# A change to a kernel

A Trainium2 kernel in Tile for eight cores. Each change is traced through the code before it is run; then its result is given, and at the end why.

## The inputs

From the reference program:

~~~python
D_MODEL = 1024
BATCH = 1
SEQ = 1024
DEPTH = 1
CHUNK = 64
Q_BLOCK = 128
HEAD_DIM = 64
FOX_HEADS = 8
SB_HEADS = 8
FOX_WIDTH = FOX_HEADS * HEAD_DIM
SB_WIDTH = SB_HEADS * HEAD_DIM
MIX_WIDTH = FOX_WIDTH + SB_WIDTH
IN_SPLITS = (FOX_WIDTH, FOX_WIDTH, FOX_WIDTH, FOX_WIDTH, FOX_HEADS,
             SB_WIDTH, SB_WIDTH, SB_WIDTH, SB_WIDTH)
IN_WIDTH = 4 * FOX_WIDTH + FOX_HEADS + 4 * SB_WIDTH
DEEPNORM_ALPHA = (2.0 * DEPTH) ** 0.25
DEEPNORM_BETA = (8.0 * DEPTH) ** -0.25
LN_EPS = 1e-5
kernel_name = "hybrid_fox_stickbreaking_deepnorm_adaln"
_drawn_inputs = setup_float32
def setup_float32(seed: int = 0) -> dict:
    key = jax.random.key(0)
    ks = jax.random.split(key, 16)
    x = jax.random.normal(ks[0], (BATCH, SEQ, D_MODEL), jnp.float32)
    c = jax.random.normal(ks[1], (BATCH, D_MODEL), jnp.float32)
    w_ada = jax.random.normal(ks[2], (DEPTH, D_MODEL, 3 * D_MODEL), jnp.float32) * (0.5 * D_MODEL ** -0.5)
    b_ada = 0.02 * jax.random.normal(ks[3], (DEPTH, 3 * D_MODEL), jnp.float32)
    col_scale = []
    for idx, w in enumerate(IN_SPLITS):
        is_value = idx in (2, 6)
        col_scale.append(jnp.full((w,), DEEPNORM_BETA if is_value else 1.0, jnp.float32))
    col_scale = jnp.concatenate(col_scale)
    w_in = jax.random.normal(ks[4], (DEPTH, D_MODEL, IN_WIDTH), jnp.float32) * (D_MODEL ** -0.5) * col_scale
    b_f = 2.0 + 0.5 * jax.random.normal(ks[5], (DEPTH, FOX_HEADS), jnp.float32)
    w_out = jax.random.normal(ks[6], (DEPTH, MIX_WIDTH, D_MODEL), jnp.float32) * (MIX_WIDTH ** -0.5) * DEEPNORM_BETA
    ln_g = 1.0 + 0.02 * jax.random.normal(ks[7], (DEPTH, D_MODEL), jnp.float32)
    ln_b = 0.02 * jax.random.normal(ks[8], (DEPTH, D_MODEL), jnp.float32)
    return {"x": x, "c": c, "w_ada": w_ada, "b_ada": b_ada, "w_in": w_in, "b_f": b_f,
            "w_out": w_out, "ln_g": ln_g, "ln_b": ln_b}
def setup_float32(seed=0):
    import zlib
    import numpy as np
    out = dict(_drawn_inputs(seed))
    spreads = {}
    factors = {'b_ada': 8.0, 'b_f': 64.0, 'ln_g': 8.19, 'ln_b': 8.56}
    for name, (base, spread) in spreads.items():
        noise = np.random.default_rng([zlib.crc32(name.encode()), seed]).standard_normal(out[name].shape)
        drawn = base * np.exp(spread * noise) if base else spread * noise
        out[name] = __import__('jax').numpy.asarray(drawn.astype(out[name].dtype))
    for name, factor in factors.items():
        out[name] = (out[name] * factor).astype(out[name].dtype)
    return out
def setup_inputs():
    return {k: jnp.asarray(v).astype(jnp.bfloat16) for k, v in setup_float32(0).items()}
~~~

## The kernel

This version passes the check below. Lines that stand in the diff are not repeated here, as marked.

~~~python
import contextlib
from concourse import mybir
import concourse.bass as bass
from concourse import dve_ops
from concourse.masks import make_identity
F32 = mybir.dt.float32
BF = mybir.dt.bfloat16
AF = mybir.ActivationFunctionType
ALU = mybir.AluOpType
ALPHA = 2.0 ** 0.25
EPS = 1e-5
NEG = -1e30
GROUPS = [list(range(8))]
PIECES = [(0, 512), (512, 768), (768, 1024)]
def input_shard_spec():
    cores = ("core_a", "core_b", "hbm")
    return {"c": (None, cores), "w_ada": (None, cores, None)}
def kernel(tc, ins, outs):
    nc = tc.nc
    ET = mybir.EngineType
# ... lines 21 to 27 stand in the diff
        _body(tc, nc, ins, outs[0], pid, sb, pa, pb, pc, es)
def _body(tc, nc, ins, out, pid, sb, pa, pb, pc, es):
    x, c, w_ada, b_ada = ins["x"], ins["c"], ins["w_ada"], ins["b_ada"]
    w_in, b_f, w_out = ins["w_in"], ins["b_f"], ins["w_out"]
    ln_g, ln_b = ins["ln_g"], ins["ln_b"]
    V, A, G, PE, SP = nc.vector, nc.scalar, nc.gpsimd, nc.tensor, nc.sync
# ... lines 34 to 40 stand in the diff
        return pc.tile([128, 512], dt, name=name, tag="C")
    def after(ins_, on):
        tc.add_manual_dep(ins_.ins, on.ins.name,
                          mybir.DependencyInfo(mybir.DependencyClass.Sync, mybir.DependencyReason.DATA), reason="queue order")
    def mm(out_, lhsT, rhs, start, stop=True, skip=False, **kw):
        return PE.matmul(out_, lhsT=lhsT, rhs=rhs, start=start, stop=stop, skip_group_check=skip, **kw)
    ccol = T([128, 1], BF, "ccol")
    A.dma_start(out=ccol[:], in_=c[0:1, :].rearrange("o p -> p o"))
    bada = T([24, 128], BF, "bada")
    A.dma_start(out=bada[:], in_=b_ada[0].rearrange("(t p) -> t p", p=128))
    xm = T([128, 1024], BF, "xm")
    for i in range(2):
        SP.dma_start(out=xm[:, i * 512:(i + 1) * 512], in_=x[0, bass.ds(pid * 128, 128), i * 512:(i + 1) * 512])
    wa = T([128, 3072], BF, "wa")
    SP.dma_start(out=wa[:, 0:2048], in_=w_ada[0, :, 0:2048])
    W = T([128, 8, 513], BF, "W")
    goff = {0: (0, 2056), 1: (512, 2568), 2: (1536, 3592), 3: (1024, 3080)}
    def loadw(g):
        return [SP.dma_start(
            out=W[:, :, g * 128 + s * 64: g * 128 + (s + 1) * 64],
            in_=w_in[0, :, bass.ds(pid * 64 + goff[g][s], 64)].rearrange("(t p) c -> p t c", p=128)) for s in range(2)]
# ... lines 62 to 98 stand in the diff
    tpc = PC("tpc", BF)
    PE.transpose(tpc[:, 0:24], bada[:], idb[0:24, 0:24])
# ... lines 101 to 144 stand in the diff
    SP.dma_start(out=bfc[:], in_=b_f[0:1, bass.ds(pid, 1)].to_broadcast([128, 1]))
    SP.dma_start(out=wa[:, 2048:3072], in_=w_ada[0, :, 2048:3072])
    loadw(2)
    wo = T([128, 8, 1024], BF, "wo")
# ... lines 149 to 245 stand in the diff
    for b in range(3):
# ... lines 247 to 304 stand in the diff
    def gmm(h, ts):
        if ts[0] == 0:
            gp[h] = PC(f"gp{h}")
# ... lines 308 to 327 stand in the diff
            if zdiag:
                mm(zp[:, 0:128], idh[a][64:128, :], mh2[a][64:128, :], False, skip=True)
        Lt = T([128, n2], BF, f"L_{h}_{j}")
        L[(h, j)] = Lt
        A.activation(Lt[:], zp[:, 0:n2], AF.Softplus)
        s0 = -3.0e38 if kc == 0 else mcol[:, i, 0:1]
        V.custom_op(dve_ops.TENSOR_TENSOR_REDUCE_ADD_MAX, out=junk[kc][:, 0:n1], in0=sp[:, 0:n1], in1=nfb[:, kc * 512:kc * 512 + n1],
# ... lines 335 to 467 stand in the diff
        V.bn_aggr(mv2[:], st2[:])
# ... lines 469 to 478 stand in the diff
        V.tensor_scalar(ve[:], va[:], -1.0, EPS / (ALPHA * ALPHA), op0=ALU.mult, op1=ALU.add)
        rs2 = T([128, 1], F32, f"rs2{i}")
        G.tensor_tensor(rs2[:], ve[:], mh[:], op=ALU.pow)
        t1 = T([128, cw], F32, f"t1{i}")
# ... lines 483 to 522 stand in the diff
~~~

## The check

Each version is built for the chip and then run in the instruction-level simulator with its race detector on. The run must end, and the outputs must be finite and agree with the reference within bounds. A version can fail by a data race, a semaphore race, a deadlock, NaN or inf, wrong values, a read of memory that it has not written, or a refusal by the build. The simulator fills memory that was never written with NaN and refuses most reads of bytes that still belong to an earlier tile. Tile gives a tile its slot at its first write; tiles of one tag take their slots in the order in which the code first writes them, while other ready work may be reordered; a deadlock over slots is found when the kernel is built.

## Change 1, to the kernel above

~~~diff
--- before.py
+++ after.py
@@ -21,7 +21,7 @@
     pid = nc.sync.partition_id()
     with contextlib.ExitStack() as es:
         sb = es.enter_context(tc.sbuf_pool(name="sb", bufs=1))
-        pa = es.enter_context(tc.psum_pool(name="pa", bufs=4))
+        pa = es.enter_context(tc.psum_pool(name="pa", bufs=2))
         pb = es.enter_context(tc.psum_pool(name="pb", bufs=3))
         pc = es.enter_context(tc.psum_pool(name="pc", bufs=1))
         es.enter_context(tc.manual_schedule(engines={ET.PE, ET.Activation, ET.DVE, ET.SP, ET.Pool}))
@@ -34,7 +34,7 @@
     def T(shape, dt, name):
         return sb.tile(shape, dt, name=name)
     def PA(name, dt=F32):
-        return pa.tile([128, 512], dt, name=name, tag="A")
+        return pa.tile([128, 2, 512], dt, name=name, tag="A")
     def PB(name, dt=F32):
         return pb.tile([128, 512], dt, name=name, tag="B")
     def PC(name, dt=F32):
@@ -62,37 +62,33 @@
     loadw(3)
     SP.dma_start(out=W[:, :, 512:513], in_=w_in[0, :, bass.ds(pid + 2048, 1)].rearrange("(t p) c -> p t c", p=128))
     loadw(0)
+    pieces = []
+    for i, (a0, a1) in enumerate(PIECES):
+        R = (a1 - a0) // 8
+        nt = 128 // R
+        pieces.append(dict(i=i, a0=a0, a1=a1, w=a1 - a0, h=a0 // 512, nj=a1 // 128, R=R, nt=nt, cw=1024 // nt,
+                           Y=T([128, a1 - a0], BF, f"Y{i}"), ya=T([128, 8, R], BF, f"ya{i}"),
+                           gat=T([128, 8, 1024 // nt], BF, f"gat{i}")))
+    allcol = T([128, 8, 16], F32, "allcol")
+    allgate = T([128, 8, 8], F32, "allgate")
+    uT = [T([128, 8, 4, 128], BF, f"uT{h}") for h in range(2)]
+    bufs = [allcol, uT[0], uT[1], allgate] + [p["ya"] for p in pieces] + [p["gat"] for p in pieces]
     idb = T([128, 128], BF, "idb")
     G.memset(idb[:], 0.0)
     G.affine_select(idb[:], idb[:], pattern=[[-1, 128]], compare_op=ALU.not_equal, fill=1.0, base=0, channel_multiplier=1)
     mh = T([128, 1], F32, "mh")
     G.memset(mh[:], -0.5)
-    allcol = T([128, 8, 16], F32, "allcol")
-    allgate = T([128, 8, 8], F32, "allgate")
-    uT = [T([128, 8, 4, 128], BF, f"uT{h}") for h in range(2)]
-    cc = es.enter_context(contextlib.ExitStack())
-    cx = cc.enter_context(tc.collective(replica_groups=GROUPS, shared_outs=[allcol[:], uT[0][:], uT[1][:], allgate[:]], sems=4))
-    qf = T([128, 1024], BF, "qf")
-    kf = T([128, 1024], BF, "kf")
-    qs = T([128, 1024], BF, "qs")
-    ks = T([128, 1024], BF, "ks")
-    vf = T([128, 8, 64], BF, "vf")
-    vs = T([128, 8, 64], BF, "vs")
-    ML = T([128, 8, 128], BF, "ML")
+    cx = es.enter_context(tc.collective(replica_groups=GROUPS, shared_outs=[b_[:] for b_ in bufs], sems=len(bufs)))
+    def exchange(k, src, **pat):
+        n_ = cx.remote_dma_broadcast_einops(bufs[k][:] if k not in (1, 2) else bufs[k][:].rearrange("p r t s -> p r (t s)"),
+                                            src, remote_sem=cx.sems[k], **pat)
+        return lambda: cx.wait_inc(cx.sems[k], n_, acquire=[bufs[k][:]])
     wrm = T([128, 512], BF, "wrm")
     V.memset(wrm[:], 0.0)
-    V.memset(ML[:], 0.0)
-    V.memset(qf[64:128, :], 0.0)
-    V.memset(kf[64:128, :], 0.0)
-    V.memset(kf[96:98, :], 1.0)
-    V.memset(qs[0:64, :], 0.0)
-    V.memset(ks[0:64, :], 0.0)
-    ones64 = T([128, 64], BF, "ones64")
-    V.memset(ones64[:], 1.0)
-    ones1 = T([1, 128], BF, "ones1")
-    V.memset(ones1[:], 1.0)
-    selS = T([128, 8, 32], BF, "selS")
-    V.memset(selS[:], 1.0)
+    def warm(n, name):
+        d_ = PC(name)
+        for _ in range(n):
+            mm(d_[:], wrm[:, 0:128], wrm[:], True)
     th = T([128, 1], F32, "th")
     cs = T([128, 1], BF, "cs")
     A.activation(th[:], ccol[:], AF.Tanh, scale=0.5)
@@ -101,44 +97,41 @@
     V.scalar_tensor_tensor(cs[:], th[:], 1.0, ccol[:], op0=ALU.add, op1=ALU.mult)
     bT = T([128, 24], F32, "bT")
     V.tensor_copy(bT[:], tpc[:, 0:24])
-    def warm(n):
-        dump = PC(f"dump{n}")
-        for _ in range(n):
-            mm(dump[:], wrm[:, 0:128], wrm[:], True)
-    warm(2)
-    def rstd_of(var_ap, eps, name):
-        ve = T([128, 1], F32, name + "e")
-        rs = T([128, 1], F32, name + "r")
-        V.tensor_scalar(ve[:], var_ap, eps, None, op0=ALU.add)
-        G.tensor_tensor(rs[:], ve[:], mh[:], op=ALU.pow)
-        return rs
+    ones64 = T([128, 64], BF, "ones64")
+    G.memset(ones64[:], 1.0)
+    ones1 = T([1, 128], BF, "ones1")
+    G.memset(ones1[:], 1.0)
+    selS = T([128, 8, 32], BF, "selS")
+    G.memset(selS[:], 1.0)
     G.affine_select(selS[:], selS[:], pattern=[[1, 8], [-1, 32]], compare_op=ALU.is_gt, fill=0.0, base=0, channel_multiplier=0)
     st = T([128, 2, 6], F32, "st")
     mv = T([128, 2], F32, "mv")
     for i in range(2):
         V.bn_stats(st[:, i, :], xm[:, i * 512:(i + 1) * 512])
     V.bn_aggr(mv[:], st[:].rearrange("p a b -> p (a b)"))
-    rs1 = rstd_of(mv[:, 1:2], EPS, "rs1")
+    ve1 = T([128, 1], F32, "ve1")
+    rs1 = T([128, 1], F32, "rs1")
+    V.tensor_scalar(ve1[:], mv[:, 1:2], EPS, None, op0=ALU.add)
+    G.tensor_tensor(rs1[:], ve1[:], mh[:], op=ALU.pow)
+    pm = PC("pm")
+    for j in range(16):
+        mm(pm[:, j:j + 1], wa[:, j * 128:(j + 1) * 128], cs[:], True)
     nmr = T([128, 1], F32, "nmr")
     xn = T([128, 1024], BF, "xn")
     xnT = [T([128, 512], BF, f"xnT{h}") for h in range(2)]
     V.scalar_tensor_tensor(nmr[:], mv[:, 0:1], -1.0, rs1[:], op0=ALU.mult, op1=ALU.mult)
     A.activation(xn[:, 512:1024], xm[:, 512:1024], AF.Identity, bias=nmr[:, 0:1], scale=rs1[:, 0:1])
     V.tensor_scalar(xn[:, 0:512], xm[:, 0:512], mv[:, 0:1], rs1[:, 0:1], op0=ALU.subtract, op1=ALU.mult)
-    pm = PC("pm")
+    col = T([128, 24], F32, "col")
+    V.tensor_scalar(col[:, 0:16], pm[:, 0:16], 0.5, None, op0=ALU.mult)
+    rcv_col = exchange(0, col[:, 0:16], repeat="R p f -> S p R f")
+    rcv_u = []
     for h in range(2):
         tp = PB(f"tp{h}", BF)
         for t in range(4):
             PE.transpose(tp[:, t * 128:(t + 1) * 128], xn[:, (h * 4 + t) * 128:(h * 4 + t + 1) * 128], idb[:])
-        if h == 0:
-            for j in range(16):
-                mm(pm[:, j:j + 1], wa[:, j * 128:(j + 1) * 128], cs[:], True)
         last_ev = V.tensor_copy(xnT[h][:], tp[:])
-    col = T([128, 24], F32, "col")
-    V.tensor_scalar(col[:, 0:16], pm[:, 0:16], 0.5, None, op0=ALU.mult)
-    inc1 = cx.remote_dma_broadcast_einops(uT[0][:].rearrange("p r t s -> p r (t s)"), xnT[0][:], remote_sem=cx.sems[1], repeat="R p f -> S p R f")
-    inc = cx.remote_dma_broadcast_einops(allcol[:], col[:, 0:16], remote_sem=cx.sems[0], repeat="R p f -> S p R f")
-    inc2 = cx.remote_dma_broadcast_einops(uT[1][:].rearrange("p r t s -> p r (t s)"), xnT[1][:], remote_sem=cx.sems[2], repeat="R p f -> S p R f")
+        rcv_u.append(exchange(1 + h, xnT[h][:], repeat="R p f -> S p R f"))
     for ins_ in loadw(1):
         after(ins_, last_ev)
     bfc = T([128, 1], BF, "bfc")
@@ -149,97 +142,106 @@
     wv = w_out[0].rearrange("(s r d) c -> s d r c", s=2, d=64)
     for s in range(2):
         SP.dma_start(out=wo[s * 64:(s + 1) * 64, :, :], in_=wv[s])
-    xr, lng, lnb = [], {}, {}
-    for i, (q0, q1) in enumerate(PIECES):
-        R = (q1 - q0) // 8
-        nt = 128 // R
-        cw = 1024 // nt
-        t_ = T([128, cw], BF, f"xr{i}")
+    lng, lnb = {}, {}
+    for p in pieces:
+        i, R, nt, cw = p["i"], p["R"], p["nt"], p["cw"]
+        p["xr"] = T([128, cw], BF, f"xr{i}")
         for e in range(nt):
-            SP.dma_start(out=t_[e * R:(e + 1) * R, :], in_=x[0, bass.ds(pid * R + q0, R), e * cw:(e + 1) * cw])
-        xr.append(t_)
+            SP.dma_start(out=p["xr"][e * R:(e + 1) * R, :], in_=x[0, bass.ds(pid * R + p["a0"], R), e * cw:(e + 1) * cw])
         if R not in lng:
             lng[R] = T([128, cw], BF, f"lng{R}")
             lnb[R] = T([128, cw], BF, f"lnb{R}")
             for e in range(nt):
                 SP.dma_start(out=lng[R][e * R:(e + 1) * R, :], in_=ln_g[0:1, e * cw:(e + 1) * cw].to_broadcast([R, cw]))
                 SP.dma_start(out=lnb[R][e * R:(e + 1) * R, :], in_=ln_b[0:1, e * cw:(e + 1) * cw].to_broadcast([R, cw]))
-    G.affine_select(ks[0:32, :].rearrange("p (b k) -> p b k", b=8), ks[0:32, :].rearrange("p (b k) -> p b k", b=8),
-                    pattern=[[-1, 8], [0, 128]], compare_op=ALU.not_equal, fill=-1.0, base=0, channel_multiplier=1)
-    ctri = T([128, 128], F32, "ctri")
-    G.memset(ctri[:], 1.0)
-    G.affine_select(ctri[:], ctri[:], pattern=[[1, 128]], compare_op=ALU.is_ge, fill=0.0, base=0, channel_multiplier=-1)
-    onesf = T([128, 128], F32, "onesf")
-    G.memset(onesf[:], 1.0)
-    idh = [T([128, 128], BF, f"idh{a}") for a in range(2)]
-    mh2 = [T([128, 128], BF, f"mh2{a}") for a in range(2)]
-    for a in range(2):
-        G.memset(idh[a][:], 0.0)
-        G.memset(mh2[a][:], 0.0)
-        for s in range(2):
-            r = slice(s * 64, s * 64 + 64)
-            G.affine_select(idh[a][r, :], idh[a][r, :], pattern=[[-1, 128]], compare_op=ALU.not_equal, fill=1.0, base=a * 64, channel_multiplier=1)
-        G.affine_select(mh2[a][0:64, :], mh2[a][0:64, :], pattern=[[-1, 128]], compare_op=ALU.is_ge, fill=NEG, base=a * 64, channel_multiplier=1)
-        G.affine_select(mh2[a][64:128, :], mh2[a][64:128, :], pattern=[[1, 128]], compare_op=ALU.is_gt, fill=NEG, base=-a * 64, channel_multiplier=-1)
-    idn = T([128, 128], BF, "idn")
-    G.memset(idn[:], 0.0)
-    G.affine_select(idn[:], idn[:], pattern=[[-1, 128]], compare_op=ALU.not_equal, fill=-1.0, base=0, channel_multiplier=1)
-    mF = T([128, 128], BF, "mF")
-    mS = T([128, 128], BF, "mS")
-    G.memset(mF[:], 0.0)
-    G.memset(mS[:], 0.0)
-    G.affine_select(mF[:], mF[:], pattern=[[1, 128]], compare_op=ALU.is_ge, fill=NEG, base=0, channel_multiplier=-1)
-    G.affine_select(mS[:], mS[:], pattern=[[1, 128]], compare_op=ALU.is_gt, fill=NEG, base=0, channel_multiplier=-1)
-    ntri = T([128, 128], BF, "ntri")
-    G.memset(ntri[:], -1.0)
-    G.affine_select(ntri[:], ntri[:], pattern=[[-1, 128]], compare_op=ALU.is_ge, fill=0.0, base=0, channel_multiplier=1)
-    pairM = {}
-    for R in lng:
-        nt = 128 // R
-        pairM[R] = T([128, 128], F32, f"pairM{R}")
-        G.memset(pairM[R][:], 0.0)
-        for k in range(-(nt - 1), nt):
-            G.affine_select(pairM[R][:], pairM[R][:], pattern=[[-1, 128]], compare_op=ALU.not_equal, fill=1.0 / nt, base=k * R, channel_multiplier=1)
-    cx.wait_inc(cx.sems[0], inc, acquire=[allcol[:]])
-    cx.wait_inc(cx.sems[1], inc1, acquire=[uT[0][:]])
-    cx.wait_inc(cx.sems[2], inc2, acquire=[uT[1][:]])
+    rcv_col()
+    for r_ in rcv_u:
+        r_()
     msum = T([128, 16], F32, "msum")
     V.tensor_reduce(msum[:], allcol[:].rearrange("p r j -> p j r"), axis=mybir.AxisListType.X, op=ALU.add)
+    sc1 = T([128, 8], F32, "sc1")
+    V.scalar_tensor_tensor(sc1[:], msum[:, 8:16], 1.0, bT[:, 8:16], op0=ALU.add, op1=ALU.add)
     shT = T([128, 8], BF, "shT")
     V.tensor_tensor(shT[:], msum[:, 0:8], bT[:, 0:8], op=ALU.add)
-    sc1 = T([128, 8], F32, "sc1")
-    V.scalar_tensor_tensor(sc1[:], msum[:, 8:16], 1.0, bT[:, 8:16], op0=ALU.add, op1=ALU.add)
     Wm = T([128, 8, 513], BF, "Wm")
-    def scalew(lo, hi):
+    def scalew(eng, lo, hi):
         for t in range(8):
-            V.tensor_scalar(Wm[:, t, lo:hi], W[:, t, lo:hi], sc1[:, t:t + 1], None, op0=ALU.mult)
+            eng.tensor_scalar(Wm[:, t, lo:hi], W[:, t, lo:hi], sc1[:, t:t + 1], None, op0=ALU.mult)
     bias = T([128, 3], F32, "bias")
     def biasof(gk):
         bp = PC(f"bp{gk}")
         for t in range(8):
             mm(bp[:, 0:1], W[:, t, gk * 128:(gk + 1) * 128], shT[:, t:t + 1], t == 0, t == 7)
         V.tensor_copy(bias[:, gk:gk + 1], bp[:, 0:1])
-    warm(8)
+    warm(2, "warm0")
     vbp = PC("vbp")
     for t in range(8):
         mm(vbp[0:1, 0:129], shT[:, t:t + 1], W[:, t, 384:513], t == 0, t == 7)
+    scalew(V, 384, 513)
+    scalew(G, 0, 128)
     vb = T([1, 3, 129], BF, "vb")
-    for i in range(3):
-        V.tensor_copy(vb[:, i, :], vbp[0:1, 0:129])
-    scalew(384, 513)
-    scalew(0, 128)
+    V.tensor_copy(vb[:], vbp[0:1, 0:129].rearrange("p (o c) -> p o c", o=1).to_broadcast([1, 3, 129]))
     biasof(0)
     qs8 = T([128, 1], F32, "qs8")
     V.tensor_scalar(qs8[:], bias[:, 0:1], 0.125, None, op0=ALU.mult)
+    warm(6, "warm1")
+    qa = T([128, 1024], BF, "qa")
+    ka = T([128, 1024], BF, "ka")
+    qf = T([128, 1024], BF, "qf")
+    kf = T([128, 1024], BF, "kf")
+    qs = T([128, 1024], BF, "qs")
+    ks = T([128, 1024], BF, "ks")
+    vf = T([128, 8, 64], BF, "vf")
+    vs = T([128, 8, 64], BF, "vs")
+    ML = T([128, 8, 128], BF, "ML")
+    NL = T([128, 8, 128], BF, "NL")
+    for t_ in (ks[0:64, :], ML[:], NL[:], qf[64:128, :], kf[64:128, :], qs[0:64, :]):
+        V.memset(t_, 0.0)
+    V.memset(kf[96:98, :], 1.0)
+    V.memset(qf[96:101, :], 1.0)
+    ctri = T([128, 128], F32, "ctri")
+    onesf = T([128, 128], F32, "onesf")
+    idf = T([128, 128], F32, "idf")
+    idn = T([128, 128], BF, "idn")
+    idh = [T([128, 128], BF, f"idh{a}") for a in range(2)]
+    mh2 = [T([128, 128], BF, f"mh2{a}") for a in range(2)]
+    mF = T([128, 128], BF, "mF")
+    mS = T([128, 128], BF, "mS")
+    ntri = T([128, 128], BF, "ntri")
+    pairM = {R: T([128, 128], F32, f"pairM{R}") for R in lng}
+    for t_, v_ in [(ctri, 1.0), (onesf, 1.0), (idf, 0.0), (idn, 0.0), (idh[0], 0.0), (idh[1], 0.0), (mh2[0], 0.0), (mh2[1], 0.0),
+                   (mF, 0.0), (mS, 0.0), (ntri, -1.0)] + [(m_, 0.0) for m_ in pairM.values()]:
+        V.memset(t_[:], v_)
+    ks8 = ks[0:32, :].rearrange("p (b k) -> p b k", b=8)
+    G.affine_select(ks8, ks8, pattern=[[-1, 8], [0, 128]], compare_op=ALU.not_equal, fill=-1.0, base=0, channel_multiplier=1)
+    G.affine_select(ctri[:], ctri[:], pattern=[[1, 128]], compare_op=ALU.is_ge, fill=0.0, base=0, channel_multiplier=-1)
+    G.affine_select(idn[:], idn[:], pattern=[[-1, 128]], compare_op=ALU.not_equal, fill=-1.0, base=0, channel_multiplier=1)
+    for a in range(2):
+        for s in range(2):
+            r = slice(s * 64, s * 64 + 64)
+            G.affine_select(idh[a][r, :], idh[a][r, :], pattern=[[-1, 128]], compare_op=ALU.not_equal, fill=1.0, base=a * 64, channel_multiplier=1)
+        G.affine_select(mh2[a][0:64, :], mh2[a][0:64, :], pattern=[[-1, 128]], compare_op=ALU.is_ge, fill=NEG, base=a * 64, channel_multiplier=1)
+        G.affine_select(mh2[a][64:128, :], mh2[a][64:128, :], pattern=[[1, 128]], compare_op=ALU.is_gt, fill=NEG, base=-a * 64, channel_multiplier=-1)
     vp = [PB(f"vp{b}") for b in range(3)]
-    for b in range(3):
-        n = 3 if b < 2 else 2
-        mm(vp[b][:, 0:n * 129], ones1[:], vb[:, 0:n, :].rearrange("p a b -> p (a b)"), True)
-    for half in range(2):
+    def vmm(half):
         for sti in range(8):
             b, i = divmod(sti, 3)
             for t in range(4 * half, 4 * half + 4):
                 mm(vp[b][:, i * 129:(i + 1) * 129], uT[half][:, sti, t % 4, :], Wm[:, t, 384:513], False, skip=True)
+    QK = [PA(f"qk{gk}") for gk in range(2)]
+    def qk(gk, ts):
+        for t in ts:
+            for h in range(2):
+                mm(QK[gk][:, h, :], Wm[:, t, gk * 128:(gk + 1) * 128], uT[t // 4][:, 4 * h:4 * h + 4, t % 4, :], t == 0, t == 7)
+    for b in range(3):
+        n = 3 if b < 2 else 2
+        mm(vp[b][:, 0:n * 129], ones1[:], vb[:, 0:n, :].rearrange("p a b -> p (a b)"), True)
+    vmm(0)
+    qk(0, range(0, 4))
+    vmm(1)
+    qk(0, range(4, 8))
+    scalew(G, 128, 256)
+    biasof(1)
     negb = T([128, 1], F32, "negb")
     V.tensor_scalar(negb[:], bfc[:], -1.0, None, op0=ALU.mult)
     nlf = T([128, 8], F32, "nlf")
@@ -247,58 +249,66 @@
         n = 3 if b < 2 else 2
         v3 = vp[b][:, 0:n * 129].rearrange("p (a b) -> p a b", b=129)
         A.activation(nlf[:, b * 3:b * 3 + n], v3[:, :, 128], AF.Softplus, bias=negb[:], scale=-1.0)
+    for b in range(3):
+        n = 3 if b < 2 else 2
+        v3 = vp[b][:, 0:n * 129].rearrange("p (a b) -> p a b", b=129)
         V.tensor_copy(vf[:, b * 3:b * 3 + n, :], v3[:, :, 0:64])
-        V.tensor_copy(vs[:, b * 3:b * 3 + n, :], v3[:, :, 64:128])
-    QK = [[PA(f"qk{gk}{h}") for h in range(2)] for gk in range(2)]
-    def qk(gk):
-        for t in range(8):
-            for h in range(2):
-                mm(QK[gk][h][:], Wm[:, t, gk * 128:(gk + 1) * 128], uT[t // 4][:, 4 * h:4 * h + 4, t % 4, :], t == 0, t == 7)
-    qk(0)
-    for h in range(2):
-        hs = slice(h * 512, (h + 1) * 512)
-        V.tensor_scalar(qf[0:64, hs], QK[0][h][0:64, :], bias[0:64, 0:1], 0.125, op0=ALU.add, op1=ALU.mult)
-        A.activation(qs[64:128, hs], QK[0][h][64:128, :], AF.Identity, bias=qs8[64:128, 0:1], scale=0.125)
-    scalew(128, 256)
-    biasof(1)
+        A.copy(vs[:, b * 3:b * 3 + n, :], v3[:, :, 64:128])
     nlx = T([128, 8], F32, "nlx")
     zer = T([128, 8], F32, "zer")
     V.memset(zer[:], 0.0)
     V.memset(nlx[:, 0:1], 0.0)
     V.tensor_tensor_scan(nlx[:, 1:8], nlf[:, 0:7], zer[:, 0:7], 0.0, op0=ALU.add, op1=ALU.add)
-    qk(1)
+    V.tensor_scalar(qa[:, 0:512], QK[0][:, 0, :], bias[:, 0:1], 0.125, op0=ALU.add, op1=ALU.mult)
+    A.activation(qa[:, 512:1024], QK[0][:, 1, :], AF.Identity, bias=qs8[:, 0:1], scale=0.125)
+    qk(1, range(0, 4))
     nfp = PC("nfp")
     mm(nfp[:, 0:8], ctri[:], nlf[:], True, False)
     mm(nfp[:, 0:8], onesf[:], nlx[:], False, True)
     nf = T([128, 8], F32, "nf")
+    r1 = T([128, 8], F32, "nr1")
+    r2 = T([128, 8], F32, "nr2")
+    nhl = T([128, 2, 8], BF, "nhl")
     V.tensor_copy(nf[:], nfp[:, 0:8])
-    nhi = T([128, 8], BF, "nhi")
-    nlo = T([128, 8], BF, "nlo")
-    V.tensor_copy(nhi[:], nf[:])
-    V.tensor_tensor(nlo[:], nf[:], nhi[:], op=ALU.subtract)
-    for h in range(2):
-        hs = slice(h * 512, (h + 1) * 512)
-        V.tensor_scalar(kf[0:64, hs], QK[1][h][0:64, :], bias[0:64, 1:2], None, op0=ALU.add)
-        A.activation(ks[64:128, hs], QK[1][h][64:128, :], AF.Identity, bias=bias[64:128, 1:2])
-    pg = PC("pg")
-    for j in range(8):
-        mm(pg[:, j:j + 1], wa[:, (16 + j) * 128:(17 + j) * 128], cs[:], True)
-    V.tensor_scalar(col[:, 16:24], pg[:, 0:8], 0.5, None, op0=ALU.mult)
-    inc3 = cx.remote_dma_broadcast_einops(allgate[:], col[:, 16:24], remote_sem=cx.sems[3], repeat="R p f -> S p R f")
-    cx.wait_inc(cx.sems[3], inc3, acquire=[allgate[:]])
-    cc.close()
+    V.tensor_copy(nhl[:, 0, :], nf[:])
+    V.tensor_tensor(r1[:], nf[:], nhl[:, 0, :], op=ALU.subtract)
+    V.tensor_copy(nhl[:, 1, :], r1[:])
+    V.tensor_tensor(r2[:], r1[:], nhl[:, 1, :], op=ALU.subtract)
+    G.tensor_copy(NL[:, :, 98], nhl[:, 0, :])
+    G.tensor_copy(NL[:, :, 99], nhl[:, 1, :])
+    G.tensor_copy(NL[:, :, 100], r2[:])
+    qk(1, range(4, 8))
     nfb = T([128, 1024], F32, "nfb")
     for h in range(2):
         nbp = PB(f"nbp{h}")
         for b in range(4):
             bl = h * 4 + b
-            mm(nbp[:, b * 128:(b + 1) * 128], nhi[:, bl:bl + 1].to_broadcast([128, 128]), idb[:], True, False)
-            mm(nbp[:, b * 128:(b + 1) * 128], nlo[:, bl:bl + 1].to_broadcast([128, 128]), idb[:], False, True)
+            for z in range(2):
+                mm(nbp[:, b * 128:(b + 1) * 128], nhl[:, z, bl:bl + 1].to_broadcast([128, 128]), idb[:], z == 0, z == 1)
         A.copy(nfb[:, h * 512:(h + 1) * 512], nbp[:])
-    scalew(256, 384)
+    V.tensor_scalar(ka[:, 0:512], QK[1][:, 0, :], bias[:, 1:2], None, op0=ALU.add)
+    A.activation(ka[:, 512:1024], QK[1][:, 1, :], AF.Identity, bias=bias[:, 1:2])
+    scalew(G, 256, 384)
     biasof(2)
     gb2 = T([128, 1], F32, "gb2")
     V.tensor_scalar(gb2[:], bias[:, 2:3], 0.5, None, op0=ALU.mult)
+    G.tensor_copy(qf[0:64, :], qa[0:64, :])
+    G.tensor_copy(qs[64:128, :], qa[64:128, :])
+    G.tensor_copy(kf[0:64, :], ka[0:64, :])
+    G.tensor_copy(ks[64:128, :], ka[64:128, :])
+    pg = PC("pg")
+    for j in range(8):
+        mm(pg[:, j:j + 1], wa[:, (16 + j) * 128:(17 + j) * 128], cs[:], True)
+    V.tensor_scalar(col[:, 16:24], pg[:, 0:8], 0.5, None, op0=ALU.mult)
+    exchange(3, col[:, 16:24], repeat="R p f -> S p R f")()
+    G.affine_select(mF[:], mF[:], pattern=[[1, 128]], compare_op=ALU.is_ge, fill=NEG, base=0, channel_multiplier=-1)
+    G.affine_select(mS[:], mS[:], pattern=[[1, 128]], compare_op=ALU.is_gt, fill=NEG, base=0, channel_multiplier=-1)
+    G.affine_select(ntri[:], ntri[:], pattern=[[-1, 128]], compare_op=ALU.is_ge, fill=0.0, base=0, channel_multiplier=1)
+    G.affine_select(idf[:], idf[:], pattern=[[-1, 128]], compare_op=ALU.not_equal, fill=1.0, base=0, channel_multiplier=1)
+    for R, m_ in pairM.items():
+        nt = 128 // R
+        for k in range(-(nt - 1), nt):
+            G.affine_select(m_[:], m_[:], pattern=[[-1, 128]], compare_op=ALU.not_equal, fill=1.0 / nt, base=k * R, channel_multiplier=1)
     gb = [T([128, 512], F32, f"gb{h}") for h in range(2)]
     gs = [T([128, 512], F32, f"gs{h}") for h in range(2)]
     gp = {}
@@ -308,20 +318,23 @@
         for t in ts:
             mm(gp[h][:], Wm[:, t, 256:384], uT[t // 4][:, 4 * h:4 * h + 4, t % 4, :], t == 0, t == 7)
         if ts[-1] == 7:
-            V.tensor_scalar(gb[h][:], gp[h][:], bias[:, 2:3], None, op0=ALU.add)
+            A.activation(gb[h][:], gp[h][:], AF.Identity, bias=bias[:, 2:3])
     L = {}
     mcol = T([128, 8, 2], F32, "mcol")
     junk = [T([128, 512], BF, f"junk{i}") for i in range(2)]
+    zhold = []
     def first(i, kc, h, j):
         n1 = min(512, (i + 1) * 128 - kc * 512)
         q0, q1 = max(j * 128, h * 512), (h + 1) * 512
         n2 = q1 - q0
         sp = PB(f"s1_{i}_{kc}")
-        zp = PA(f"z1_{h}_{j}")
+        if len(zhold) == 0:
+            zhold.extend([PA(f"z1_{h}_{j}")] * 2)
+        zp = zhold.pop()[:, len(zhold), :]
         sdiag = kc * 512 + n1 == (i + 1) * 128
         zdiag = q0 == j * 128
-        mm(sp[:, 0:n1], qf[0:64, i * 128:(i + 1) * 128], kf[0:64, kc * 512:kc * 512 + n1], True)
-        mm(zp[:, 0:n2], ks[64:128, j * 128:(j + 1) * 128], qs[64:128, q0:q1], True)
+        mm(sp[:, 0:n1], qa[0:64, i * 128:(i + 1) * 128], ka[0:64, kc * 512:kc * 512 + n1], True)
+        mm(zp[:, 0:n2], ka[64:128, j * 128:(j + 1) * 128], qa[64:128, q0:q1], True)
         for a in range(2):
             if sdiag:
                 mm(sp[:, n1 - 128:n1], idh[a][0:64, :], mh2[a][0:64, :], False, skip=True)
@@ -335,133 +348,126 @@
                     s0=s0, s1=1.0, accum_out=mcol[:, i, kc:kc + 1])
     def msplit(h):
         m = mcol[:, 4 * h:4 * h + 4, h]
-        r1 = T([128, 4], F32, f"r1_{h}")
+        r1_ = T([128, 4], F32, f"r1_{h}")
         mlv = ML[:, 4 * h:4 * h + 4, :]
         V.tensor_copy(mlv[:, :, 96], m)
-        V.tensor_tensor(r1[:], m, mlv[:, :, 96], op=ALU.subtract)
-        V.tensor_copy(mlv[:, :, 97], r1[:])
+        V.tensor_tensor(r1_[:], m, mlv[:, :, 96], op=ALU.subtract)
+        V.tensor_copy(mlv[:, :, 97], r1_[:])
     def mrow(h):
         mp = PC(f"mp{h}")
         for b in range(4):
             mm(mp[:, b * 128:(b + 1) * 128], ML[:, 4 * h + b, :], idn[:], True)
-        V.tensor_copy(qf[96:98, h * 512:(h + 1) * 512], mp[96:98, :])
+        A.copy(qf[96:98, h * 512:(h + 1) * 512], mp[96:98, :])
+    def nrow(h):
+        np_ = PC(f"nr{h}")
+        for b in range(4):
+            mm(np_[:, b * 128:(b + 1) * 128], NL[:, 4 * h + b, :], idb[:], True)
+        A.copy(kf[96:101, h * 512:(h + 1) * 512], np_[96:101, :])
+        G.memset(kf[96:98, h * 512:(h + 1) * 512], 1.0)
     def suffix(h):
         sp = PC(f"suf{h}")
         js = list(range(0 if h == 0 else 1, 4 * h + 4))
         started = set()
         for j in js:
             lo = max(j * 128 - h * 512, 0)
-            for qd in range(lo // 128, 4):
-                mm(sp[qd * 32:(qd + 1) * 32, 0:128], selS[:, j, :], L[(h, j)][:, qd * 128 - lo:qd * 128 - lo + 128],
-                   qd not in started, skip=True, tile_position=(0, qd * 32))
-                started.add(qd)
-        for qd in range(4):
-            V.tensor_copy(qs[0:8, h * 512 + qd * 128:h * 512 + (qd + 1) * 128], sp[qd * 32:qd * 32 + 8, 0:128])
+            for e in range(2):
+                l2 = max(lo, e * 256)
+                if l2 < (e + 1) * 256:
+                    mm(sp[e * 64:e * 64 + 32, l2 - e * 256:256], selS[:, j, :], L[(h, j)][:, l2 - lo:(e + 1) * 256 - lo],
+                       e not in started, skip=True, tile_position=(0, e * 64))
+                    started.add(e)
+        for e in range(2):
+            A.copy(qs[0:8, h * 512 + e * 256:h * 512 + (e + 1) * 256], sp[e * 64:e * 64 + 8, 0:256])
     p0 = [(0, 0, 0, 3), (1, 0, 0, 2), (2, 0, 0, 1), (3, 0, 0, 0)]
     p1 = [(4, 0, 1, 0), (4, 1, 1, 7), (5, 0, 1, 1), (5, 1, 1, 6), (6, 0, 1, 2), (6, 1, 1, 5), (7, 0, 1, 3), (7, 1, 1, 4)]
-    gmm(0, range(0, 4))
+    gmm(0, range(0, 8))
     for p in p0[:2]:
         first(*p)
-    gmm(0, range(4, 8))
+    nrow(0)
     for p in p0[2:]:
         first(*p)
     msplit(0)
     gmm(1, range(0, 4))
-    for p in p1[:3]:
+    for p in p1[:2]:
         first(*p)
     gmm(1, range(4, 8))
-    for p in p1[3:6]:
+    for p in p1[2:4]:
+        first(*p)
+    suffix(0)
+    for p in p1[4:6]:
         first(*p)
     mrow(0)
     for p in p1[6:]:
         first(*p)
+    nrow(1)
     msplit(1)
-    suffix(0)
     gsum = T([128, 8], F32, "gsum")
+    gT = T([128, 8], BF, "gT")
+    gall = T([128, 1024], BF, "gall")
+    wg = [T([128, 1024], BF, f"wg{r}") for r in range(8)]
     V.tensor_reduce(gsum[:], allgate[:].rearrange("p r j -> p j r"), axis=mybir.AxisListType.X, op=ALU.add)
     V.tensor_tensor(gsum[:], gsum[:], bT[:, 16:24], op=ALU.add)
-    gT = T([128, 8], BF, "gT")
     V.tensor_scalar(gT[:], gsum[:], 0.5 / ALPHA, None, op0=ALU.mult)
-    gall = T([128, 1024], BF, "gall")
-    wg = [T([128, 1024], BF, f"wg{r}") for r in range(8)]
     def gateall():
         for h in range(2):
             gtp = PB(f"gtp{h}")
             for r in range(4):
                 mm(gtp[:, r * 128:(r + 1) * 128], gT[:, 4 * h + r:4 * h + r + 1].to_broadcast([128, 128]), idb[:], True)
             V.tensor_copy(gall[:, h * 512:(h + 1) * 512], gtp[:])
-        for r in range(5):
+        for r in range(4):
             G.tensor_tensor(wg[r][:], wo[:, r, :], gall[:], op=ALU.mult)
-    pieces = []
-    for i, (a0, a1) in enumerate(PIECES):
-        pieces.append(dict(i=i, a0=a0, a1=a1, w=a1 - a0, h=a0 // 512, nj=a1 // 128, R=(a1 - a0) // 8,
-                           Y=T([128, a1 - a0], BF, f"Y{i}")))
-    def scores(pc_, j):
-        i, h = pc_["i"], pc_["h"]
-        q0, q1 = max(j * 128, pc_["a0"]), pc_["a1"]
+    def wgv():
+        for r in range(4, 8):
+            V.tensor_tensor(wg[r][:], wo[:, r, :], gall[:], op=ALU.mult)
+    def scores(p, j):
+        i, h = p["i"], p["h"]
+        q0, q1 = max(j * 128, p["a0"]), p["a1"]
         n = q1 - q0
         diag = q0 == j * 128
         if j == 0:
-            pc_["ofs"] = PB(f"ofs{i}")
-            pc_["rs"] = PB(f"rs{i}")
-        sp = PA(f"s2_{i}_{j}")
-        mm(sp[:, 0:n], kf[:, j * 128:(j + 1) * 128], qf[:, q0:q1], True)
+            p["ofs"] = PB(f"ofs{i}")
+            p["rs"] = PB(f"rs{i}")
+        sp = PA(f"se_{i}_{j}")
+        lo = q0 - max(j * 128, h * 512)
+        mm(sp[:, 0, 0:n], kf[:, j * 128:(j + 1) * 128], qf[:, q0:q1], True)
+        mm(sp[:, 1, 0:n], ks[:, j * 128:(j + 1) * 128], qs[:, q0:q1], True)
         if diag:
-            mm(sp[:, 0:128], idb[:], mF[:], False, skip=True)
-        P = T([128, n], BF, f"P_{i}_{j}")
-        A.activation(P[:], sp[:, 0:n], AF.Exp, bias=nf[:, j:j + 1])
-        ep = PA(f"e_{i}_{j}")
-        lo = q0 - max(j * 128, h * 512)
-        mm(ep[:, 0:n], ks[:, j * 128:(j + 1) * 128], qs[:, q0:q1], True)
-        mm(ep[:, 0:n], ntri[:], L[(h, j)][:, lo:lo + n], False, skip=True)
-        if diag:
-            mm(ep[:, 0:128], idb[:], mS[:], False, skip=True)
-        w = T([128, n], BF, f"w_{i}_{j}")
-        A.activation(w[:], ep[:, 0:n], AF.Exp)
-        pc_[j] = (P, w)
-    def pv(pc_, j):
-        P, w = pc_[j]
-        q0, q1 = max(j * 128, pc_["a0"]), pc_["a1"]
-        lo, wd = q0 - pc_["a0"], pc_["w"]
-        ofs, rs = pc_["ofs"], pc_["rs"]
-        mm(ofs[0:64, lo:wd], vf[:, j, :], P[:], j == 0, skip=True)
-        mm(ofs[64:128, lo:wd], vs[:, j, :], w[:], j == 0, skip=True)
-        hw = wd // 2
-        if lo < hw:
-            mm(rs[0:64, lo:hw], ones64[:], P[:, 0:hw - lo], j == 0, skip=True)
-        l2 = max(lo, hw)
-        mm(rs[64:128, l2 - hw:hw], ones64[:], P[:, l2 - lo:wd - lo], j == 0, skip=True)
-    def finish_attn(pc_):
-        i, wd, h = pc_["i"], pc_["w"], pc_["h"]
-        hw = wd // 2
-        go = pc_["a0"] - h * 512
+            mm(sp[:, 0, 0:128], idb[:], mF[:], False, skip=True)
+            mm(sp[:, 1, 0:128], idb[:], mS[:], False, skip=True)
+        mm(sp[:, 1, 0:n], ntri[:], L[(h, j)][:, lo:lo + n], False, skip=True)
+        Pw = T([128, 2, n], BF, f"Pw_{i}_{j}")
+        A.activation(Pw[:], sp[:, :, 0:n], AF.Exp)
+        p[j] = Pw
+    def pv(p, j):
+        Pw = p[j]
+        lo, wd = max(j * 128, p["a0"]) - p["a0"], p["w"]
+        ofs, rs = p["ofs"], p["rs"]
+        for b in range(lo // 128, wd // 128):
+            mm(rs[:, b:b + 1], Pw[:, 0, b * 128 - lo:(b + 1) * 128 - lo], ones64[:, 0:1], j == 0 and b == 0, skip=True)
+        mm(ofs[0:64, lo:wd], vf[:, j, :], Pw[:, 0, :], j == 0, skip=True)
+        mm(ofs[64:128, lo:wd], vs[:, j, :], Pw[:, 1, :], j == 0, skip=True)
+    def fin1(p):
+        i, nb = p["i"], p["w"] // 128
+        p["rc"] = T([128, nb], F32, f"rc{i}")
+        V.reciprocal(p["rc"][:], p["rs"][:, 0:nb])
+    def fin2(p):
+        i, wd, h = p["i"], p["w"], p["h"]
+        go = p["a0"] - h * 512
         gg = gs[h]
-        rc = T([64, wd], F32, f"rc{i}")
-        for s in range(2):
-            V.reciprocal(rc[:, s * hw:(s + 1) * hw], pc_["rs"][s * 64:(s + 1) * 64, 0:hw])
-        V.tensor_tensor(gg[0:64, go:go + wd], gg[0:64, go:go + wd], rc[:], op=ALU.mult)
-        V.tensor_tensor(pc_["Y"][:], pc_["ofs"][:, 0:wd], gg[:, go:go + wd], op=ALU.mult)
-        R = pc_["R"]
-        ya = T([128, 8, R], BF, f"ya{i}")
-        with tc.collective(replica_groups=GROUPS, shared_outs=[ya[:]], sems=1) as c_:
-            inc_ = c_.remote_dma_broadcast_einops(ya[:], pc_["Y"][:].rearrange("p (s f) -> p s f", s=8), remote_sem=c_.sems[0], rearrange="R P S F -> S P R F")
-            c_.wait_inc(c_.sems[0], inc_, acquire=[ya[:]])
-        pc_["ya"] = ya
-    def outproj(pc_):
-        i, R = pc_["i"], pc_["R"]
-        nt = 128 // R
-        cw = 1024 // nt
+        rb = PC(f"rb{i}")
+        for b in range(wd // 128):
+            mm(rb[0:64, b * 128:(b + 1) * 128], p["rc"][:, b:b + 1].to_broadcast([128, 64]), idf[:], True)
+        V.tensor_tensor(gg[0:64, go:go + wd], rb[0:64, 0:wd], gg[0:64, go:go + wd], op=ALU.mult)
+        V.tensor_tensor(p["Y"][:], p["ofs"][:, 0:wd], gg[:, go:go + wd], op=ALU.mult)
+        exchange(4 + i, p["Y"][:].rearrange("p (s f) -> p s f", s=8), rearrange="R P S F -> S P R F")()
+    def outproj(p):
+        i, R, nt, cw = p["i"], p["R"], p["nt"], p["cw"]
         op = PC(f"op{i}")
-        pc_["op"] = op
-        mm(op[:, 0:cw], idb[:], xr[i][:], True, skip=True)
+        p["op"] = op
+        mm(op[:, 0:cw], idb[:], p["xr"][:], True, skip=True)
         for r in range(8):
             for e in range(nt):
-                mm(op[e * R:(e + 1) * R, 0:cw], pc_["ya"][:, r, :], wg[r][:, e * cw:(e + 1) * cw], False, skip=True, tile_position=(0, e * R))
-    def ln2(pc_):
-        i, R = pc_["i"], pc_["R"]
-        nt = 128 // R
-        cw = 1024 // nt
-        op = pc_["op"]
+                mm(op[e * R:(e + 1) * R, 0:cw], p["ya"][:, r, :], wg[r][:, e * cw:(e + 1) * cw], False, skip=True, tile_position=(0, e * R))
         st2 = T([128, 6], F32, f"st2{i}")
         mv2 = T([128, 2], F32, f"mv2{i}")
         V.bn_stats(st2[:], op[:, 0:cw])
@@ -469,10 +475,13 @@
         mq = T([128, 2], F32, f"mq{i}")
         V.tensor_copy(mq[:, 0:1], mv2[:, 0:1])
         V.scalar_tensor_tensor(mq[:, 1:2], mv2[:, 0:1], mv2[:, 0:1], mv2[:, 1:2], op0=ALU.mult, op1=ALU.add)
+        p["mq"] = mq
+    def ln2(p):
+        i, R, nt, cw, op = p["i"], p["R"], p["nt"], p["cw"], p["op"]
         pp = PA(f"pp{i}")
-        mm(pp[:, 0:2], pairM[R][:], mq[:], True)
+        mm(pp[:, 0, 0:2], pairM[R][:], p["mq"][:], True)
         m_ = T([128, 2], F32, f"mm{i}")
-        V.tensor_copy(m_[:], pp[:, 0:2])
+        V.tensor_copy(m_[:], pp[:, 0, 0:2])
         va = T([128, 1], F32, f"va{i}")
         V.scalar_tensor_tensor(va[:], m_[:, 0:1], m_[:, 0:1], m_[:, 1:2], op0=ALU.mult, op1=ALU.subtract)
         ve = T([128, 1], F32, f"ve{i}")
@@ -483,40 +492,40 @@
         V.scalar_tensor_tensor(t1[:], op[:, 0:cw], m_[:, 0:1], lng[R][:], op0=ALU.subtract, op1=ALU.mult)
         res = T([128, cw], BF, f"res{i}")
         V.scalar_tensor_tensor(res[:], t1[:], rs2[:, 0:1], lnb[R][:], op0=ALU.mult, op1=ALU.add)
-        gat = T([128, 8, cw], BF, f"gat{i}")
-        with tc.collective(replica_groups=GROUPS, shared_outs=[gat[:]], sems=1) as c_:
-            inc_ = c_.remote_dma_broadcast_einops(gat[:], res[:], remote_sem=c_.sems[0], repeat="R P F -> S P R F")
-            c_.wait_inc(c_.sems[0], inc_, acquire=[gat[:]])
-        ov = out[0, pc_["a0"]:pc_["a1"], :].rearrange("(r w) (e c) -> e w r c", r=8, e=nt)
+        exchange(4 + len(pieces) + i, res[:], repeat="R P F -> S P R F")()
+        ov = out[0, p["a0"]:p["a1"], :].rearrange("(r w) (e c) -> e w r c", r=8, e=nt)
         for e in range(nt):
-            (SP, A)[e % 2].dma_start(out=ov[e], in_=gat[e * R:(e + 1) * R, :, :])
+            SP.dma_start(out=ov[e], in_=p["gat"][e * R:(e + 1) * R, :, :])
     def tanhs():
         for h in range(2):
             tg = T([128, 512], F32, f"tg{h}")
             A.activation(tg[:], gb[h][:], AF.Tanh, scale=0.5)
             V.scalar_tensor_tensor(gs[h][:], tg[:], 1.0, gb[h][:], op0=ALU.add, op1=ALU.mult)
     units = [(p, j) for p in pieces for j in range(p["nj"])]
-    hooks = {1: lambda: (gateall(), mrow(1), suffix(1)), 2: tanhs}
     LAG = 2
-    tail = {}
-    for idx in range(len(units) + LAG):
+    todo = {}
+    def at(idx, f, *a_):
+        todo.setdefault(idx, []).append((f, a_))
+    at(1, gateall)
+    at(1, suffix, 1)
+    at(1, mrow, 1)
+    at(2, tanhs)
+    at(3, wgv)
+    idx = 0
+    while idx < len(units) + LAG or any(k >= idx for k in todo):
         if idx < len(units):
             scores(*units[idx])
-        if idx in hooks:
-            hooks[idx]()
-        if idx >= LAG:
+        if LAG <= idx < len(units) + LAG:
             p, j = units[idx - LAG]
             pv(p, j)
             if j == p["nj"] - 1:
-                finish_attn(p)
-                tail[idx + 3] = p
-        if idx == 3:
-            for r in range(5, 8):
-                V.tensor_tensor(wg[r][:], wo[:, r, :], gall[:], op=ALU.mult)
-        if idx in tail:
-            p = tail.pop(idx)
-            outproj(p)
-            ln2(p)
-    for idx in sorted(tail):
-        outproj(tail[idx])
-        ln2(tail[idx])
+                fin1(p)
+                last = p is pieces[-1]
+                at(idx + 1, fin2, p)
+                if last:
+                    at(idx + 2, warm, 8, "warm2")
+                at(idx + (3 if last else 7), outproj, p)
+                at(idx + (4 if last else 9), ln2, p)
+        for f, a_ in todo.pop(idx, []):
+            f(*a_)
+        idx += 1
~~~

### Trace

1. The hunks in order.
   - `pa` goes from 4 to 2 buffers, and `PA` tiles become `[128, 2, 512]`, two banks each.
   - `pieces`, `ya` and `gat` move to the front. One collective has `sems=len(bufs)`, and `exchange` serves indices 0 to 9.
   - Constants move between V and G, `warm` takes a name, and `pm` moves up.
   - `vb` becomes one broadcast copy, and `qk` is split by t. `qa`/`ka` are new, copied by G into `qf/qs/kf/ks`. `NL` carries three parts of `nf`.
   - `gmm` evacuates on A, and `zhold` pairs the z tiles.
   - `suffix` uses two column halves, and `nrow` is new.
   - `scores` uses one `Pw` and one exponential. `pv` sums rows into columns of `rs`.
   - `fin1`/`fin2` use `rb` in tag C. `outproj` and `ln2` are separate.
   - The driver becomes a `todo` table.

2. Does PSUM fit? `pa` takes 2 tiles of 4 KiB (4 banks), `pb` 3 and `pc` 1: 8 banks. The Trainium skill's PSUM page gives 8, so it fits exactly. Each matmul writes `sp[:, 0, ...]` or `sp[:, 1, ...]`, one bank each.

3. `zhold.pop()[:, len(zhold), :]`: does the index run off? The list starts with two copies. The pop is evaluated first, so the length is 1 and then 0. Twelve calls use six tiles with banks 1 and 0. In bounds.

4. Are the new operands written first? `qa[:, 0:512]` is written by V and `qa[:, 512:1024]` by A from `QK[0]`; `ka` likewise from `QK[1]`; both precede `first`. `NL` is zeroed by V, then columns 98 to 100 are filled by G before `nrow`. `idf` is zeroed by V and selected by G before `rb` reads it.

5. Do the `kf` and `qf` rows give the same score? `nrow` writes rows 96 to 100: rows 96 and 97 as zeros, then `G.memset(kf[96:98, ...], 1.0)`; rows 98 to 100 hold the parts of `nf`. In `qf`, rows 98 to 100 stay 1.0 and rows 96 and 97 receive `mrow`. The product adds `nf[k]` and the negated maximum, which replaces `bias=nf[:, j:j + 1]`. Values hold.

6. `suffix`: does the first matmul of each half cover all 256 columns? For h=0, j=0, lo=0: `l2` is 0 and 256, so both halves are full. For h=1, j=1, lo=0 as well. Later j accumulate. The halves start at partitions 0 and 64, which are different quadrants, so neither start clears the other's bits.

7. `rs[:, b:b+1]` has start only for `j == 0 and b == 0`. That start clears the whole bank. Columns 1 and up at j=0 then find clear bits and overwrite. Later j add. Matches the skill's first idiom for groups sharing a bank.

8. Semaphore indices: `bufs` holds 4+3+3 = 10 entries. `exchange(4 + i)` uses 4 to 6 and `exchange(4 + len(pieces) + i)` uses 7 to 9. Each is incremented and awaited once per core. No two exchanges share a semaphore.

9. Tag B in the driver, three slots. Units: piece 0 has 0 to 3, piece 1 has 4 to 9, piece 2 has 10 to 17. At idx 6, `pv` of unit 4 first writes `rs1` and `ofs1` while `ofs0` still waits for `fin2`. `rs0` was released by the reciprocal of `fin1` at idx 5, so two slots are available. At idx 12, `rs2` and `ofs2` need two slots while `ofs1` is held; `ofs0` was freed at idx 6 and `rs1` at idx 11. Closes.

10. Tag C before the driver, one slot. `vbp` is read by `vb` before `bp0`; `bp0`, `bp1`, `nfp`, `bp2` and `pg` are each evacuated before the next. `gp[1]` stays open across `gmm(1, 0..4)` and `gmm(1, 4..8)`, but the `first` calls in between use tags A and B only. No cycle there.

11. Tag C in the driver. The calendar is computed from `idx = last unit + LAG`:
   - piece 0: idx 5, so `fin2` at 6, `outproj` at 5+7 = 12, `ln2` at 5+9 = 14;
   - piece 1: idx 11, so `fin2` at 12, `outproj` at 18, `ln2` at 20;
   - piece 2: idx 19, so `fin2` at 20, `warm` at 21, `outproj` at 22, `ln2` at 23.
   At 12, `outproj(p0)` was registered at idx 5 and `fin2(p1)` at idx 11, so `todo[12]` runs `outproj(p0)` first and then `fin2(p1)`.

12. What does that do to the one slot? `outproj(p0)` writes `op0 = PC("op0")`. `op0` is read by `V.bn_stats(st2[:], op[:, 0:cw])` and again in `ln2`: `V.scalar_tensor_tensor(t1[:], op[:, 0:cw], ...)`, issued at idx 14. `fin2(p1)` at idx 12 then takes `rb1 = PC("rb1")` and writes it by PE. With `bufs=1`, `rb1` needs `op0` released, so it waits for `t1`.

13. Can `t1` run first? `t1` reads `m_`, copied by V from `pp`, and `pp` is the PE matmul `mm(pp[:, 0, 0:2], pairM[R][:], p["mq"][:], True)` issued at idx 14, behind the `rb1` matmuls on PE. On V as well, `fin2`'s multiply that reads `rb1` stands ahead of `t1`. `tc.manual_schedule(engines={ET.PE, ET.Activation, ET.DVE, ET.SP, ET.Pool})` names all the engines, so the code's order is the order on each. Chain: `rb1` waits for `t1`, `t1` for `pp` through `m_`, and `pp` sits behind `rb1`. A cycle.

14. Could anything loosen it? The old code called `outproj` and `ln2` back to back, so no tag C tile came between. At idx 20 the order is `ln2(p1)`, then `fin2(p2)`, which is harmless. Idx 22 and 23 have no tag C tile between them. Only idx 12 is crossed, but it arises on every schedule that keeps the written order. Only a scheduler free to hoist `pp` and `t1` past `fin2(p1)` would escape.

15. Weighing: operands, bounds, accumulation bits and semaphores closed. The slot cycle at idx 12 is fixed by the constants 7, 9 and 1 and the single tag C buffer, and it is met when the kernel is built. The forecast is a deadlock over that slot.

Verdict before the run: it deadlocks (chance of passing: 7 in 100).

### Result

The version deadlocked.

~~~text
concourse.bass_interp.DeadlockException: Deadlock detected!
Tile rb1_1058 (needed by I-1059, InstMatmult from kernel.py::46) is waiting for a slot of tag 'C' of pool 'pc' (bufs=1); all of that tag's slots are held by op0_1033.
If the tiles on a line above must be live at the same time, raise bufs= for their tag or give some of them another tag.
Core 0, ins I-1060, InstMatmult from kernel.py::46 deadlocked waiting for instruction I-1059, InstMatmult from kernel.py::46 to start in instruction I-1060
Core 0, ins I-1061, InstTensorTensor from kernel.py::460 deadlocked waiting for instruction I-1059, InstMatmult from kernel.py::46 to complete in instruction I-1061
Core 0, ins I-1061, InstTensorTensor from kernel.py::460 deadlocked waiting for instruction I-1060, InstMatmult from kernel.py::46 to complete in instruction I-1061
Core 0, ins I-1062, InstTensorTensor from kernel.py::461 deadlocked waiting for instruction I-1061, InstTensorTensor from kernel.py::460 to complete in instruction I-1062
Core 0, ins I-1063, InstRemoteDMABroadcastHostgenTriggerAnt from kernel.py::83 deadlocked waiting for instruction I-1062, InstTensorTensor from kernel.py::461 to complete in instruction I-1063
Core 0, ins I-1064, InstRemoteWaitInc from kernel.py::85 deadlocked waiting for instruction I-1063, InstRemoteDMABroadcastHostgenTriggerAnt from kernel.py::83 to complete in instruction I-1064
Core 0, ins I-1066, InstMatmult from kernel.py::46 deadlocked waiting for instruction I-1060, InstMatmult from kernel.py::46 to start in instruction I-1066
Core 0, ins I-1068, InstMatmult from kernels/tile_own_15efde0f
~~~

## Trying a fix

Steps 11 to 13 found this: `rb1` (I-1059) waits for the one tag 'C' slot of `pc`, held by `op0`, whose last read is behind it. This repair keeps `fin2` out of each `outproj`/`ln2` pair; moving `outproj` by one index keeps them separate.

~~~diff
--- before.py
+++ after.py
@@ -525,5 +525,5 @@
                 if last:
                     at(idx + 2, warm, 8, "warm2")
-                at(idx + (3 if last else 7), outproj, p)
+                at(idx + (3 if last else 8), outproj, p)
                 at(idx + (4 if last else 9), ln2, p)
         for f, a_ in todo.pop(idx, []):
~~~

Piece 0 now has `fin2(p1)` at 12, `outproj(p0)` at 13 and `ln2(p0)` at 14. Piece 1 has `outproj` at 19 and `ln2` at 20, and `todo[20]` runs `ln2(p1)`, registered at 11, before `fin2(p2)`, registered at 19. `rb1` is read before `op0` needs the slot. No buffer is added, so the eight banks still suffice. The remaining risk is a race or wrong value that the deadlock hid. Chance of passing: 82 in 100.

The patched version passed the check.

The run confirms that the calendar with `outproj` of piece 0 at 13 and of piece 1 at 19 builds and passes; the patched version was not run on a chip. The patch cures the fault and adds no waits beyond the new order. It gives up one driver step between `outproj` and `ln2` for pieces 0 and 1. Changing 9 to 7 in `at(idx + (4 if last else 9), ln2, p)` is another place, not run.

## Why change 1 failed

The rule is that a tile keeps its slot until its last use, and, by the check's account of slots, tiles of one tag take slots in the order in which the code first writes them. With one buffer, the first write of another tile of the tag inside that span waits for the last use, and the build deadlocks when that last use in turn stands behind the write, as the last read of `op0` stands behind the write of `rb1`. In the passing kernel `finish_attn` used no tag C tile, and `outproj` and `ln2` ran back to back.

On a chip. The build stops while the instructions are being ordered, so no program exists and nothing reaches a chip.

The trace in hindsight. Steps 11 to 13 decided the verdict and hold: recounting 5+7, 5+9 and 11+1 gives the indices that the trace used.

Step 13 took it that the written order holds on each engine, and step 14 left open a scheduler free to hoist. The failing build did not move the matmul into `pp` ahead of the one into `rb1`, which settles that for this version.

The patched version leaves the lines of steps 2 to 10 as they are, and it passes. So the bounds, the accumulation bits, the semaphores and the tag B slots hid no second fault that this check finds.

To carry over. When a change splits a block so that a tile of a one-buffer tag stays live over several driver steps, list every other first write of that tag between its first write and its last read, in the order of the calendar, and see whether the last read stands behind one of them, by data or by an engine's order.
